# A change to a kernel

A Trainium2 kernel in raw Bass. Each change is traced through the code before it is run; then its result is given, and at the end why.

## The inputs

From the reference program:

~~~python
D_MODEL = 1024
BATCH = 1
SEQ = 512
DEPTH = 2
GRID_W = 64
CTX_LEN = 256
N_Q_HEADS = 8
N_KV_HEADS = 2
HEAD_DIM = 64
ATTN_WIDTH = N_Q_HEADS * HEAD_DIM
KV_WIDTH = N_KV_HEADS * HEAD_DIM
Q_BLOCK = 128
ROPE_THETA = 10000.0
POOL_WINDOWS = (2, 4, 8, 16)
N_POOL_GROUPS = 4
POOL_GROUP_DIM = 128
POOL_WIDTH = N_POOL_GROUPS * POOL_GROUP_DIM
MIX_IN_WIDTH = ATTN_WIDTH + 2 * KV_WIDTH + POOL_WIDTH
MIX_OUT_WIDTH = ATTN_WIDTH + POOL_WIDTH
CONV_WIDTH = D_MODEL
CONV_K = 3
N_EXPERTS = 16
EXPERT_FF = 1024
CAPACITY_FACTOR = 2
NORM_EPS = 1e-6
DEEPNORM_ALPHA = (2 * DEPTH) ** 0.25
DEEPNORM_BETA = (8 * DEPTH) ** -0.25
LRU_WIDTH = D_MODEL // 2
LRU_BLOCKS = 8
LRU_BLOCK = LRU_WIDTH // LRU_BLOCKS
CONV_WIDTH_2 = 4
LRU_C = 8.0
RET_HEADS = 8
RET_DIM = 64
RET_WIDTH = RET_HEADS * RET_DIM
RET_CHUNK = 128
RET_THETA = 10000.0
AB_IN = 2 * LRU_WIDTH + 4 * RET_WIDTH
AB_OUT = LRU_WIDTH + RET_WIDTH
NSA_HEADS = 16
NSA_KV_GROUPS = 4
NSA_HEAD_DIM = 64
CMP_LEN = 32
SLC_LEN = 64
def setup_inputs(seed=0):
    out = dict(first_inputs(seed))
    for name, value in second_inputs(seed + 1).items():
        if name != "x":
            out[name + "_2"] = value
    return out
def setup_inputs(seed=0):
    import zlib
    import numpy as np
    out = dict(_drawn_inputs(seed))
    spreads = {}
    factors = {'ctx': 8.0,
     'c_ctx': 3.017,
     'b_mod': 5.708,
     'q_norm_g': 8.0,
     'k_norm_g': 8.0,
     'pool_scale': 8.0,
     'attn_norm_2': 5.291,
     'gate_a_b_2': 8.0,
     'gate_x_b_2': 8.0,
     'cmp_pe_k_2': 64.0,
     'cmp_pe_v_2': 64.0,
     'ffn_norm_2': 5.931,
     'final_norm_2': 32.632}
    for name, (base, spread) in spreads.items():
        noise = np.random.default_rng([zlib.crc32(name.encode()), seed]).standard_normal(out[name].shape)
        drawn = base * np.exp(spread * noise) if base else spread * noise
        out[name] = __import__('jax').numpy.asarray(drawn.astype(out[name].dtype))
    for name, factor in factors.items():
        out[name] = (out[name] * factor).astype(out[name].dtype)
    return out
~~~

## The kernel

This version passes the check below. Parts that the changes do not touch are left out, as marked.

~~~python
from contextlib import ExitStack
from itertools import islice
import numpy as np
import concourse.bass as bass
from concourse import mybir
F32 = mybir.dt.float32
F32R = mybir.dt.float32r
ALU = mybir.AluOpType
ACT = mybir.ActivationFunctionType
AX = mybir.AxisListType.X
P = 128
D = 1024
S = 512
NT = S // P
NC = D // P
CTX = 256
DH = 64
E = 16
CAP = 2 * S // E
# ... lines 20 to 25 left out
HALF = 512
# ... lines 27 to 37 left out
class Lane:
# ... lines 39 to 43 left out
    def wait_ge(self, sem, value):
        if value > self.seen.get(sem.name, 0):
            self.seen[sem.name] = value
            self.eng.wait_ge(sem, value)
# ... lines 48 to 55 left out
        self.k.note(("end", stage, self.name), self.sem, self.n)
class Psum:
    def __init__(self, k, ap):
        self.k, self.ap = k, ap
        self.place = {}
        self.begin()
    def begin(self):
        self.holder, self.turn = [None] * 8, {}
    def take(self, T, job, ring=(0, 8), n=1):
        lo, hi = ring
        at = -(-self.turn.get(ring, 0) // n) * n
        self.turn[ring] = at + n
        i = lo + at % (hi - lo)
        for b in range(i, i + n):
            if self.holder[b] is not None:
                freed = self.k.every("free", *self.holder[b])
                assert freed or self.k.counting, self.holder[b]
                for sem, value in freed:
                    T.wait_ge(sem, value)
# ... lines 75 to 80 stand in the diff
class Arena:
    def __init__(self, nc, offset, words):
        self.nc, self.offset, self.words, self.at, self.made = nc, offset, words, 0, 0
    def place(self, at, shape, dtype=F32):
        n = int(np.prod(shape))
        self.made += 1
# ... lines 87 to 92 left out
    def __call__(self, *shape, dtype=F32):
        n = int(np.prod(shape))
        assert self.at + n <= self.words, (self.at, n, self.words)
# ... lines 96 to 102 left out
class Ring:
# ... lines 104 to 107 left out
    def begin(self):
        self.slots = list(range(len(self.base)))
# ... lines 110 to 127 left out
    def load_parts(self, Y, key, chunks, cols, parts):
        assert chunks * cols <= SLOT
# ... lines 130 to 136 left out
        self.count[i] = self.count.get(i, 0) + 16 * len(parts)
# ... lines 138 to 153 left out
        for key, src, _ in self.plan:
# ... lines 155 to 158 left out
        key, src, take = self.plan[i]
# ... lines 160 to 163 left out
    def hi(self, A, i):
        view, hi, lo = self.views(i)
        A.wait_ge(*self.k.at("landed", self.plan[i][0]))
        A.wait_ge(*self.k.at("unit used", self.n0 + i - 2))
        act(A, hi, view, ACT.Copy, ("unit hi", self.n0 + i))
    def lo(self, V, i):
        view, hi, lo = self.views(i)
        key = self.plan[i][0]
# ... lines 172 to 181 left out
def ts(V, out, a, s1, s2, op0, op1, *names):
    V.wait_ge(*V.last())
    if op1 is None:
        V.eng.tensor_scalar(out, a, s1, None, op0).then_inc(*V.mark(*names))
    else:
        V.eng.tensor_scalar(out, a, s1, s2, op0, op1).then_inc(*V.mark(*names))
# ... lines 188 to 202 left out
def act(A, out, in_, fn, *names, **kw):
    A.wait_ge(*A.last())
    A.eng.activation(out, in_, fn, **kw).then_inc(*A.mark(*names))
# ... lines 206 to 219 left out
def tr(T, k, out, in_, *names):
    n = in_.shape[0]
    ins = T.eng.transpose(out, in_, k.ident[0:n, 0:n])
    if names:
        ins.then_inc(*T.mark(*names))
# ... lines 225 to 259 left out
class Kernel:
# ... lines 261 to 268 left out
        self.T, self.V, self.A, self.G, self.Y = (
            Lane(self, n, self.sem(f"{n}_done")) for n in ("pe", "dve", "act", "pool", "sync"))
        self.psum = Psum(self, ctx.enter_context(nc.psum_tensor("psum", [P, 8, HALF], F32))[:, :, :])
        ring = sbuf("weight_ring", [P, N_SLOTS, SLOT])
# ... lines 273 to 282 left out
        place = self.arena.place
        self.unit_region = low
        self.unit_bufs = [[place(low + (2 * i + j) * UNIT, [UNIT], F32R) for j in range(2)] for i in range(2)]
        self.ring = Ring(self, [(ring[:, i, :], self.sem(f"slot{i}_landed")) for i in range(N_SLOTS)],
                         [(place(low + i * SLOT, [SLOT]), self.sem(f"more_slot{i}_landed")) for i in range(MORE_SLOTS)])
        self.ring.low = [nc.alloc_sbuf_tensor_at(f"ring_low{i}", [P, SLOT], F32R, offset=ring_at + 4 * i * SLOT)[:, :]
                         for i in range(N_SLOTS)]
# ... lines 290 to 296 left out
    def note(self, name, sem, value):
        if self.counting:
            self.table.setdefault(name, []).append((sem, value))
        else:
            assert (sem, value) in self.table[name], name
    def at(self, *name):
        got = self.table.get(name)
        if got is None:
            assert self.counting or name[0] == "unit used" and name[1] < 0, name
            return self.T.sem, 0
        assert len(got) == 1, name
        return got[0]
# ... lines 309 to 314 left out
        if key not in self.load_sems:
# ... lines 316 to 320 left out
def rows(w, c0, c1, n0, n1):
# ... lines 322 to 346 left out
def feature_bank(k, T, units, i, j, x, job, last, ring=(0, 8), chunk=None):
    hi, lo = units.ready(T, i)
    s = slice(j * P, (j + 1) * P)
    bank = k.psum.take(T, job, ring)
# ... lines 351 to 357 left out
def feature_pe(k, T, units, x, job, chunk=None):
    at = 0
# ... lines 360 to 364 left out
def token_pe(k, T, units, tiles, job, width, total, ring=(0, 8), between=None):
    banks = []
    c0 = 0
    for i in range(len(units)):
        hi, lo = units.ready(T, i)
# ... lines 370 to 396 left out
    def act(self, A):
        k, m = self.k, self.mods[0]
        A.wait_ge(*k.at("cond zero"))
        A.wait_ge(*k.at("loaded", "cond"))
        for i in range(2):
            act(A, m["cond"][:, :, i], m["raw"][:, i, :], ACT.Silu, ("cond", i))
# ... lines 403 to 406 left out
        self.k, self.layer, self.m, self.ring = k, layer, m, ring
        self.key = ("mod", layer)
# ... lines 409 to 417 left out
    def products(self, T, j, ring=None):
# ... lines 419 to 422 left out
        bank = k.psum.take(T, (*self.key, j), ring or self.ring)
# ... lines 424 to 430 left out
    def sums(self, T, i, ring=None):
# ... lines 432 to 434 left out
        bank = k.psum.take(T, (*self.key, "sum", i), ring or self.ring)
# ... lines 436 to 439 left out
    def part_out(self, lane, j, before=None):
# ... lines 441 to 452 left out
        bank = k.psum.of((*self.key, "sum", i)).rearrange("p (n g r) -> p n r g", n=4, g=4)
# ... lines 454 to 522 left out
def spread_pe(k, T, key, diag, ring=(0, 7)):
    for half in range(2):
        T.wait_ge(*k.at("diag", key))
        T.wait_ge(*k.at("ones"))
        bank = k.psum.take(T, (key, "spread", half), ring)
# ... lines 528 to 530 left out
class PostNorm(Nothing):
    alone, reader = False, None
    def __init__(self, k, key, gate_cols, gain_name, bias_name, layer):
        self.k, self.key, self.gate_cols, self.layer = k, key, gate_cols, layer
        self.names = gain_name, bias_name
        self.gain, self.bias = k.arena(D), k.arena(D)
# ... lines 537 to 554 left out
        job = (self.key, "out", t, half)
# ... lines 556 to 560 left out
    def z_of(self, t, half=None):
        z = self.z[:, t % self.z.shape[1], :]
        return z if half is None else z[:, half * HALF:(half + 1) * HALF]
# ... lines 564 to 569 left out
    def stats(self, V, t):
        k = self.k
        b = t % 2
        if t >= self.z.shape[1]:
            V.wait_ge(*k.at("full", self.reader, "turn", t - self.z.shape[1], 1))
        for half in range(2):
# ... lines 576 to 586 left out
    def gained(self, V, t):
        k = self.k
        V.wait_ge(*k.at(self.key, "norm", t))
# ... lines 590 to 594 left out
    def norm_act(self, A, t):
# ... lines 596 to 599 left out
        A.wait_ge(*k.at(self.key, "shift", t))
# ... lines 601 to 603 left out
    def norm_pool(self, G, t):
        k = self.k
        if t < NT - 1:
            G.wait_ge(*k.at(self.key, "gained", t))
            G.wait_ge(*G.last())
            G.eng.tensor_tensor(k.h[:, t, :], k.h[:, t, :], self.bias, ALU.add).then_inc(*G.mark((self.key, "h", t)))
class SumNorm(PostNorm):
    def __init__(self, k, key, memory, gain_name, bias_name, layer):
        self.k, self.key, self.layer = k, key, layer
        self.names = gain_name, bias_name
        self.gain, self.bias, self.z = memory.gain, memory.bias, memory.z
        self.st, self.mv, self.r = memory.st, memory.mv, memory.r
    def combine(self, V, t, half):
        job = (self.key, "out", t, half)
        V.wait_ge(*self.k.at("full", *job))
        return self.k.psum.of(job)
    def norms_dve(self, V, after=None):
# ... lines 621 to 633 left out
        for half in range(2):
# ... lines 635 to 638 left out
    for half in range(2):
        k.ring.load(Y, (key, half), rows(w, 0, NC, half * HALF, (half + 1) * HALF))
def project_out_tile(k, T, key, xT, t, ring=(0, 7)):
    for half in range(2):
        T.wait_ge(*k.at("landed", (key, half)))
        w = k.ring.pieces[(key, half)]
        job = (key, "out", t, half)
        bank = k.psum.take(T, job, ring)
# ... lines 647 to 652 left out
    def __init__(self, k, key, before, m, w, xT, gain, bias, layer, heads=False, rest=None):
        self.k, self.key, self.before, self.w, self.xT, self.heads = k, key, before, w, xT, heads
        self.norm = PostNorm(k, key, m["cols"][:, 16:24, 0], gain, bias, layer)
# ... lines 656 to 662 left out
        for half in range(2):
# ... lines 664 to 684 left out
    def act(self, A):
        self.k.fence(A, self.before)
        self.norm.spread(A, 0)
        for t in range(NT):
            if t == NT - 1:
                self.norm.norm_act(A, t)
            if t:
                for q in range(2 if t < NT - 1 else 1):
                    self.next.turned_out(A, t - 1, q)
            if t < NT - 1:
                self.norm.norm_act(A, t)
            if 0 < t < NT - 1:
                self.next.split_act(A, t - 1)
        A.end(self.key)
        self.next.turned_out(A, NT - 1, 0)
        for t in (NT - 2, NT - 1):
            self.next.split_act(A, t)
# ... lines 702 to 723 left out
def rotate(V, x0, x1, out0, out1, cos, sin, tmp, shape, read=(), done=()):
    n, heads, half = shape
# ... lines 726 to 743 left out
class AttnInputs(Nothing):
    KEY = "attn in"
    KV, FILL, TURN, Q = (0, 3), (2, 4), (0, 2), (4, 8)
# ... lines 747 to 760 left out
        self.half = k.arena.place(cat + 6 * S, (2, HALF))
# ... lines 762 to 804 left out
    def pe(self, T):
# ... lines 806 to 822 left out
        banks = [k.psum.take(T, ("q", "in", h), self.Q, 2) for h in range(2)]
# ... lines 824 to 857 left out
        for half in range(2):
# ... lines 859 to 896 left out
        at = 0 if what == "k" else 16 + 16 * what[1]
        return self.st[:, at:at + n]
    def root(self, A, what, n):
        s = self.stat(what, n)
        A.wait_ge(*self.k.at("mean square", what))
# ... lines 902 to 907 left out
        for half in range(2):
# ... lines 909 to 961 left out
    def turn(self, V, x, t0, tiles, heads, *names):
# ... lines 963 to 968 left out
class Attention(Nothing):
    KEY = "attention"
# ... lines 971 to 976 left out
        k.arena.at = inputs.heads_end
# ... lines 978 to 1033 left out
        for i, bank, at, n0, n1 in ((0, 0, 0, 0, 512), (1, 1, 256, 0, 256), (1, 2, 0, 256, self.N), (0, 1, 0, 512, self.N)):
# ... lines 1035 to 1053 left out
    def turned(self, lane, n, i, k0):
        k = self.k
        g, t = self.steps[n]
        job = ("pt", n, i, k0)
        lane.wait_ge(*k.at("full", *job))
        if n >= 2:
            lane.wait_ge(*k.at("turned used", n - 2))
        PT = self.PT[n % 2]
        if k0 == 0:
            evac(lane, PT[:, i, 0:4, :], k.psum.of(job).rearrange("p (a b) -> p a b", a=4), ("free", *job))
        else:
            evac(lane, PT[:, :, 4:6, :], k.psum.of(job).rearrange("p (h a b) -> p h a b", h=2, a=2), ("free", *job))
# ... lines 1066 to 1068 left out
        for job in ((n, 0, 0), (n, 0, 4), (n, 1, 0)):
# ... lines 1070 to 1072 left out
        bank = k.psum.of(("values", g))
# ... lines 1074 to 1082 left out
    def act(self, A):
        k = self.k
        k.fence(A, AttnInputs.KEY)
        last = len(self.steps)
        for n in range(last + 3):
            if 2 <= n < last + 2:
                self.turned(A, n - 2, 0, 0)
            if n < last:
                b = n % self.BUFS
                A.wait_ge(*k.at("max", n))
                if n >= self.BUFS:
                    A.wait_ge(*k.at("full", "pt", n - self.BUFS, 1, 0))
                for i in range(2):
                    act(A, self.prob[:, b, i, :], self.score_view(n)[:, i, :], ACT.Exp,
                        *([("exp", n), ("free", "scores", n)] if i else []),
                        bias=self.neg[:, b, i:i + 1], scale=1.0, accum_out=self.sum[:, b, i:i + 1])
            if self.last_of_group(n - 3):
                g = self.steps[n - 3][0]
                A.wait_ge(*k.at("full", "values", g))
                act(A, self.m["catT"][:, g, :], k.psum.of(("values", g)), ACT.Copy, ("free", "values", g))
            if (g := self.pool_step(n - 1)) is not None:
                A.wait_ge(*k.at("full", "p out", g))
                act(A, self.m["catT"][:, 4 + g, :], k.psum.of(("p out", g)), ACT.Copy, ("free", "p out", g),
                    scale=self.p_scale[:, g:g + 1])
            if 2 <= n < last + 2:
                self.turned(A, n - 2, 1, 0)
            self.filler.step_act(A, n)
        A.end(self.KEY)
# ... lines 1111 to 1132 left out
def feature_major_pe(k, T, key, src, ready):
    for wait in ready:
        T.wait_ge(*wait)
    for c in range(NC):
        job = (key, "turn", c)
        bank = k.psum.take(T, job)
        for t in range(NT):
            tr(T, k, bank[:, t * P:(t + 1) * P], src[:, t, c * P:(c + 1) * P], *([("full", *job)] if t == NT - 1 else []))
class ShortConv(Nothing):
    KEY = "conv"
    def __init__(self, k, m, experts):
        self.k, self.m, self.experts, self.before = k, m, experts, experts.end_key
# ... lines 1145 to 1147 left out
        k.arena.at = experts.work_at
        self.taps = k.arena(3, NC)
        self.tmp = k.arena(4, S)
        self.c_sb, self.z = k.arena(2, S), k.arena(2, S + 2)
        assert k.arena.at <= experts.cols_at
        self.norm = experts.norm
        self.gain, self.bias, self.scale, self.shift = (k.arena.place(experts.cols_at + 8 * i, (NC,)) for i in range(4))
        w = k.dram["w_conv_in"]
        plans = [column_units(("conv_in", part), w, part * D, (part + 1) * D) for part in (1, 2, 0)]
        self.units = Units(k, [u for three in zip(*plans) for u in three])
        k.arena.at = top
    def sync(self, Y):
        self.units.load(Y)
    def pool(self, G):
        self.k.fence(G, self.before)
        self.k.loads(G, "conv_taps", [(self.taps, self.k.dram["conv_w_cols"])])
# ... lines 1164 to 1191 stand in the diff
        for n in range(len(self.units)):
            if n + 1 < len(self.units):
                self.units.hi(A, n + 1)
            if n % 3 == 2:
                for j in range(2):
                    i = 2 * (n // 3) + j
                    A.wait_ge(*k.at("full", "conv", "c", i))
                    if i >= 2:
                        A.wait_ge(*k.at("free", "conv", "x", i - 2))
                    act(A, self.c_sb[:, j, :], k.psum.of(("conv", "c", i)), ACT.Copy, ("free", "conv", "c", i))
        A.end(self.KEY)
    def scales(self, V):
        k, cols = self.k, self.m["cols"]
        V.wait_ge(*k.at("loaded", "conv_norm"))
        tt(V, self.scale, self.gain, cols[:, 8:16, 0], ALU.mult)
        tt(V, self.shift, self.bias, cols[:, 8:16, 0], ALU.mult)
        tt(V, self.shift, self.shift, cols[:, 0:8, 0], ALU.add, ("conv scales",))
    def load_norm(self, G):
        d = self.k.dram
        self.k.loads(G, "conv_norm", [(v, d[n][0, :].rearrange("(c p) -> p c", p=P))
# ... lines 1212 to 1222 stand in the diff
        self.units.lo(V, 0)
        self.shifted(V, 0)
        for c in range(NC):
            if c % 2 == 0 and c + 2 < NC:
                self.shifted(V, c + 2)
            V.wait_ge(*k.at("conv u hi", c))
            tt(V, self.uT[1][:, c, :], self.tmp[:, c % 4, :], self.uT[0][:, c, :].bitcast(F32), ALU.subtract, ("conv u", c))
        fill(V, self.z, 0.0)
        V.wait_ge(*k.at("loaded", "conv_taps"))
        for n in range(len(self.units)):
# ... lines 1233 to 1237 left out
            if n < NT:
                self.norm.gained(V, n)
        V.end(self.KEY)
    def gate(self, V, i):
        k, b = self.k, i % 2
        z, y = self.z, self.yT[:, i, :]
        V.wait_ge(*k.at("free", "conv", "c", i))
        V.wait_ge(*k.at("full", "conv", "x", i))
        tt(V, z[:, b, 1:S + 1], self.c_sb[:, b, :], k.psum.of(("conv", "x", i)), ALU.mult, ("free", "conv", "x", i))
        ts(V, y, z[:, b, 0:S], self.taps[:, 0, i:i + 1], None, ALU.mult, None)
        stt(V, y, z[:, b, 1:S + 1], self.taps[:, 1, i:i + 1], y, ALU.mult, ALU.add)
        stt(V, y, z[:, b, 2:S + 2], self.taps[:, 2, i:i + 1], y, ALU.mult, ALU.add)
        V.wait_ge(*k.at("full", "conv", "b", i))
        tt(V, y, y, k.psum.of(("conv", "b", i)), ALU.mult, ("free", "conv", "b", i))
class Experts(Nothing):
# ... lines 1253 to 1255 left out
    conv = None
    ROUTING = (0, 3)
    def __init__(self, k, layer, m, before, rest=None):
        self.k, self.layer, self.before, self.rest = k, layer, before, rest
        self.key = ("experts", layer)
        self.end_key = f"scatter{layer}"
        cols = m["cols"]
        self.shift, self.scale, self.gate_cols = cols[:, 24:32, 0], cols[:, 32:40, 0], cols[:, 40:48, 0]
        place, at = k.arena.place, k.arena.at
        self.xeT = place(at, (E // 2, NC, P))
        self.high = place(at, (E // 2, NC, P), F32R)
# ... lines 1267 to 1269 left out
        low = at + NC * E * CAP
        small = low + 2 * D + 64
        self.aff, self.rank, self.slot_gate, self.mx, self.best = (
            place(small, (NT, E)), place(small + 64, (NT, E)), place(small + 128, (E,)), place(small + 144, (NT,)),
# ... lines 1274 to 1283 left out
        self.gain, self.bias, self.z = place(parts + NT * D, (D,)), place(parts + NT * D + D, (D,)), place(onehot, (4, D))
        work = self.work_at = onehot + 2 * NT * HALF
        self.cols_at = work + 5 * D
        self.uT, self.router = place(work, (2, NC, P)), place(work + 2 * D, (NC, E))
# ... lines 1288 to 1291 left out
        assert self.cols_at + 4 * NC <= k.arena.words
        self.norm = SumNorm(k, self.end_key, self, "ln_ffn_g", "ln_ffn_b", layer)
        self.after = self.source = None
    def low_of(self, pair):
        return self.low[min(pair // 2, 2)][:, pair % 2 if pair < 4 else pair - 4, :]
    def order(self):
        jobs = [(t, half) for t in range(NT) for half in range(2)]
        for e in range(E):
            yield "up", e
            if e == 0:
                yield "rows", 1
                yield "flip", 0
                yield "gates", (0, 0)
                yield "turned", 1
            if e == 2:
                yield "gates", (0, 1)
            if e in (3, 5):
                yield "rows", (e + 1) // 2
                yield "gates", (0, (e + 1) // 2)
            yield from (("gather", c) for c in range(NC) if self.BESIDE[c] == e)
            if e in (3, 5):
                yield "turned", (e + 1) // 2
            if e:
                yield "down", e - 1
            if e:
                yield "flip", e
            if e in (7, 8):
                yield from (("slots", t) for t in (2 * e - 14, 2 * e - 13))
            if e == 8:
                yield from (("gates", (1, pr)) for pr in range(4))
            if 9 <= e <= 12:
# ... lines 1323 to 1328 stand in the diff
        yield from (("back", (2, *j)) for j in jobs)
    def turn_pe(self, T, t):
        k, key = self.k, self.key
        T.wait_ge(*k.at(self.before, "norm", t))
        for q in range(2):
            job = (key, "turn", t, q)
            bank = k.psum.take(T, job, (0, 7))
            for i in range(4):
                tr(T, k, bank[:, i * P:(i + 1) * P], self.source.z_of(t)[:, long_chunk(4 * q + i)], *([("full", *job)] if i == 3 else []))
    def fused_dve(self, V):
        k = self.k
        gain, bias = self.norm_cols
        V.wait_ge(*k.at("loaded", f"router{self.layer}"))
        tt(V, self.turned_scale, gain, self.scale, ALU.mult)
        tt(V, self.turned_shift, bias, self.scale, ALU.mult)
        tt(V, self.turned_shift, self.turned_shift, self.shift, ALU.add, (self.key, "fused"))
    def logits_pe(self, T, t):
        k, key = self.k, self.key
# ... lines 1347 to 1349 left out
        bank = k.psum.of((key, "logits"))
        for q in range(2):
            T.wait_ge(*k.at("free", key, "turn", t, q))
        for c in range(NC):
            mm(T, bank[:, t * E:(t + 1) * E], self.uT[:, t % 2, c, :], self.router[:, c, :], c == 0, c == NC - 1,
               *([(key, "logits", t)] if c == NC - 1 else []))
    def turned_out(self, lane, t, q):
        k, key = self.k, self.key
        if t >= 2:
            lane.wait_ge(*k.at(key, "logits", t - 2))
        job = (key, "turn", t, q)
        lane.wait_ge(*k.at(key, "fused"))
        lane.wait_ge(*k.at("full", *job))
        for i in range(4):
# ... lines 1364 to 1366 left out
            if lane.name == "act":
                act(lane, out, x, ACT.Identity, *names, scale=self.turned_scale[:, c:c + 1], bias=self.turned_shift[:, c:c + 1])
            else:
                ts(lane, out, x, self.turned_scale[:, c:c + 1], self.turned_shift[:, c:c + 1], ALU.mult, ALU.add, *names)
# ... lines 1371 to 1374 left out
        k, key = self.k, self.key
        hi = self.h_parts[0][:, t, :]
# ... lines 1377 to 1380 left out
    def pool_loads(self, G):
# ... lines 1382 to 1387 left out
        k.loads(G, f"ones{self.layer}", [(self.ones[0:E, :], d["ones"])])
    def sync(self, Y):
# ... lines 1390 to 1393 left out
        for what, e in self.order():
            given = {("down", 0): MORE_SLOTS + 1, ("down", 1): MORE_SLOTS, ("down", 4): MORE_SLOTS - 1}.get((what, e))
            if given:
                k.ring.drop(len(k.ring.base) + given)
            for name in {"up": ("w_exp_gate", "w_exp_up"), "down": ("w_exp_down",)}.get(what, ()):
# ... lines 1399 to 1401 left out
    def pe(self, T):
        k, key = self.k, self.key
        T.wait_ge(*k.at(key, "aff"))
        bank = k.psum.take(T, (key, "affT"), self.ROUTING)
        for t in range(NT):
            tr(T, k, bank[0:E, t * P:(t + 1) * P], self.aff[:, t, :], *([("full", key, "affT")] if t == NT - 1 else []))
        spread_pe(k, T, self.end_key, self.diag, self.ROUTING)
        if self.rest:
            self.rest.rest_pe(T)
        T.wait_ge(*k.at(key, "ranks"))
        bank = k.psum.take(T, (key, "rank"), self.ROUTING)
        for t in range(NT):
            tr(T, k, bank[:, t * E:(t + 1) * E], self.work[0:E, t * P:(t + 1) * P],
               *([("full", key, "rank")] if t == NT - 1 else []))
        self.rows_pe(T, 0)
# ... lines 1417 to 1423 stand in the diff
    def act(self, A):
        k, key = self.k, self.key
        A.wait_ge(*k.at(key, "logits less max"))
        act(A, self.aff, self.aff, ACT.Exp, (key, "exp"))
        A.wait_ge(*k.at("full", self.before, "out", NT - 1, 1))
        for c in range(NC):
            act(A, self.diag[:, c, :], k.ident, ACT.Copy, *([("diag", self.end_key)] if c == NC - 1 else []),
                scale=self.gate_cols[:, c:c + 1])
        if self.rest:
            self.rest.rest_act(A)
        for half in range(2):
            A.wait_ge(*k.at("full", self.end_key, "spread", half))
            act(A, self.row[:, half * HALF:(half + 1) * HALF], k.psum.of((self.end_key, "spread", half)), ACT.Copy,
                ("free", self.end_key, "spread", half))
        self.rows_act(A, 0)
        self.turned_act(A, 0)
        for what, e in self.order():
            {"slots": self.slots_act, "up": self.up_act, "flip": self.flip_act, "rows": self.rows_act, "turned": self.turned_act}.get(what, self.nothing)(A, e)
        self.down_act(A, E - 1)
        after = self.after
        for t in range(NT):
# ... lines 1445 to 1450 stand in the diff
            after.square(A, 1)
            after.square(A, 2)
            after.units.hi(A, 0)
            after.root(A, 1, 3)
            after.square(A, 3)
            after.root(A, 3, 4)
            after.chunks_act(A)
            after.units.hi(A, 1)
        A.end(self.end_key)
    def nothing(self, lane, e):
        pass
    def dve(self, V):
        k, key = self.k, self.key
        mx, aff = self.mx, self.aff
        V.wait_ge(*k.at(key, "logits", NT - 1))
        logits = k.psum.of((key, "logits"))[:, 0:NT * E].rearrange("p (t e) -> p t e", e=E)
        reduce(V, mx, logits, ALU.max)
        tt(V, aff, logits, mx.unsqueeze(2).to_broadcast([P, NT, E]), ALU.subtract, ("free", key, "logits"), (key, "logits less max"))
# ... lines 1469 to 1471 left out
        tt(V, aff, aff, mx.unsqueeze(2).to_broadcast([P, NT, E]), ALU.mult, (key, "aff"))
        V.wait_ge(*k.at("full", key, "affT"))
        affT, work, best = self.affT[0:E, :], self.work[0:E, :], self.best[0:E, :]
        copy(V, affT, k.psum.of((key, "affT"))[0:E, :], ("free", key, "affT"))
# ... lines 1476 to 1482 left out
        ts(V, work, work, 0.0, None, ALU.is_lt, None)
        V.wait_ge(*k.at("loaded", f"ones{self.layer}"))
        V.wait_ge(*V.last())
        V.eng.tensor_tensor_scan(affT, self.ones[0:E, :], work, 0.0, ALU.mult, ALU.add).then_inc(*V.mark())
        tt(V, work, work, affT, ALU.mult, (key, "ranks"))
        V.wait_ge(*k.at("full", key, "rank"))
        copy(V, self.rank, k.psum.of((key, "rank"))[:, 0:NT * E].rearrange("p (t e) -> p t e", e=E), ("free", key, "rank"))
# ... lines 1490 to 1495 left out
        for t in range(NT):
            self.is_slot(V, 0, t, 2, E // 2)
        for t in range(NT):
            self.is_slot(V, 1, t, 0, E // 2)
        for what, e in self.order():
            {"slots": self.slots_dve, "up": self.up_dve, "down": self.down_dve, "gates": self.gates_dve, "rows": self.rows_dve, "turned": self.turned_dve,
             "gather": self.gather_dve, "back": self.back_dve}.get(what, self.nothing)(V, e)
        after = self.after
        self.norm.norms_dve(V, after)
# ... lines 1505 to 1511 left out
        V.end(self.end_key)
    def pool(self, G):
        k = self.k
        G.wait_ge(*k.at(self.end_key, "back", 0, NT - 1, 1))
        if self.conv:
            self.conv.load_norm(G)
        G.wait_ge(*k.at(self.end_key, "back", 1, NT - 1, 1))
        self.norm.pool_loads(G)
        if self.after:
            k.loads(G, "norm_gains", k.norm_gains)
            G.wait_ge(*k.at("loaded", f"{self.end_key}_gain"))
            for t in range(NT):
                self.norm.norm_pool(G, t)
        G.end(self.end_key)
# ... lines 1526 to 1530 left out
    def rows_pe(self, T, p):
        k, key = self.k, self.key
        own = slice(p * P, (p + 1) * P)
        for half in range(2):
            job = (key, "rows", p, half)
# ... lines 1536 to 1544 left out
    def turned_pe(self, T, p):
        k, key = self.k, self.key
        for half in range(2):
            T.wait_ge(*k.at("free", key, "rows", p, half))
# ... lines 1549 to 1554 left out
        job = (self.key, "rows", p, half)
# ... lines 1556 to 1565 left out
        job = (self.key, "pair", p, 0)
# ... lines 1567 to 1570 left out
    def turned_dve(self, V, p):
        k = self.k
        job = (self.key, "pair", p, 1)
        V.wait_ge(*k.at("full", *job))
        for i in range(4):
            c = 4 + i
            ts(V, self.xeT[:, p, c, :], k.psum.of(job)[:, i * P:(i + 1) * P], self.scale[:, c:c + 1],
               self.shift[:, c:c + 1], ALU.mult, ALU.add, *([("free", *job)] if i == 3 else []))
    def gather_dve(self, V, c):
        k = self.k
        job = (self.key, "gather", c)
        V.wait_ge(*k.at("full", *job))
        ts(V, self.xeT[:, 4:8, c, :], k.psum.of(job).rearrange("p (a n) -> p a n", a=4), self.scale[:, c:c + 1],
           self.shift[:, c:c + 1], ALU.mult, ALU.add, ("free", *job))
    def gather_pe(self, T, c):
        k = self.k
        job = (self.key, "gather", c)
        bank = k.psum.take(T, job)
# ... lines 1589 to 1595 left out
        k, key = self.k, self.key
        g, pr = job
        bank = k.psum.take(T, (key, "gates", *job))
# ... lines 1599 to 1604 left out
        k, key = self.k, self.key
# ... lines 1606 to 1609 left out
    def slots_pe(self, T, t):
        k, key = self.k, self.key
        for g in range(2):
            T.wait_ge(*k.at("free", key, "gather", NC - 1))
            job = (key, "slots", t, g)
            bank = k.psum.take(T, job)
            for i in range(4):
                tr(T, k, bank[:, i * P:(i + 1) * P], self.onehot[g][:, t, i * P:(i + 1) * P].bitcast(F32),
# ... lines 1618 to 1620 left out
        job = (self.key, "slots", t, g)
# ... lines 1622 to 1628 left out
    def up_pe(self, T, e):
        k, key = self.k, self.key
        for q in (range(2) if e in (0, 2, 4, 6) else ()):
            T.wait_ge(*k.at("free", key, "pair", e // 2, q))
        for c in (range(NC) if e == 8 else ()):
            T.wait_ge(*k.at("free", key, "gather", c))
# ... lines 1635 to 1649 left out
        k, key = self.k, self.key
# ... lines 1651 to 1655 left out
        k, key, b = self.k, self.key, e % 2
# ... lines 1657 to 1662 left out
    def flip_pe(self, T, e):
        k, key, b = self.k, self.key, e % 2
        T.wait_ge(*k.at(key, "hidden", e))
        bank = k.psum.take(T, (key, "hid", e))
        for i in range(4):
            tr(T, k, bank[:, i * P:(i + 1) * P], self.hid[:, b, i:HALF:4],
               *([("full", key, "hid", e)] if i == 3 else []))
    def down_pe(self, T, e):
        k, key, b = self.k, self.key, e % 2
        T.wait_ge(*k.at("free", key, "hid", e))
        bank = k.psum.take(T, (key, "down", e))
        for c in range(NC):
            piece = (key, "w_exp_down", e, c // 4)
            T.wait_ge(*k.at("landed", piece))
            x = self.hidT[:, b, c % 4, 64 * (c // 4):64 * (c // 4) + 64]
            for half in range(2):
                names = []
                if half and c % 4 == 3:
                    names.append(("weights used", piece))
                if half and c == NC - 1:
                    names.append(("full", key, "down", e))
# ... lines 1684 to 1687 left out
        hi = self.high[q, pair]
        lo, y = [x.rearrange("p (c n) -> p c n", c=NC) for x in (self.low_of(pair)[q, :], self.y[q, :])]
        return hi, lo, y, self.slot_gate[q, e:e + 1]
    def flip_act(self, A, e):
        k, key = self.k, self.key
        A.wait_ge(*k.at("full", key, "hid", e))
        if e >= 2:
            A.wait_ge(*k.at("full", key, "down", e - 2))
# ... lines 1696 to 1698 left out
    def down_act(self, A, e):
        k, key = self.k, self.key
        hi, lo, y, gate = self.y_parts(e)
        if e == E - 1:
            for half in range(2):
                s = slice(4 * half, 4 * half + 4)
                A.wait_ge(*k.at(key, "y", e, half))
                act(A, hi[:, s], y[:, s], ACT.Copy, (key, "y hi", e, half), scale=gate)
            return
        A.wait_ge(*k.at("free", key, "down", e))
        act(A, hi, y, ACT.Copy, (key, "y hi", e), scale=gate)
    def down_dve(self, V, e):
        k, key = self.k, self.key
        q = slice(64 * (e % 2), 64 * (e % 2) + 64)
        V.wait_ge(*k.at("full", key, "down", e))
        for half in range(2):
            V.wait_ge(*k.at("free", self.end_key, "spread", half))
            rows_, cols = slice(64 * half, 64 * half + 64), slice(half * HALF, (half + 1) * HALF)
            tt(V, self.y[q, cols], k.psum.of((key, "down", e))[rows_, :], self.row[rows_, cols], ALU.mult, (key, "y", e, half),
               *([("free", key, "down", e)] if half else []))
        hi, lo, y, gate = self.y_parts(e)
        if e == E - 1:
# ... lines 1721 to 1727 left out
    def back_pe(self, T, job):
        k = self.k
        i, t, half = job
        p0, p1 = self.PARTS[i]
        T.wait_ge(*k.at(self.key, "y split", 2 * p1 - 1, *([half] if p1 == E // 2 else [])))
# ... lines 1733 to 1735 left out
        name = (self.end_key, "out", t, half) if last else (self.end_key, "part", *job)
        if last and 2 * t + half >= self.AHEAD:
            self.plus_pe(T, (t, half))
        bank = k.psum.of(name) if last else k.psum.take(T, name)
        for pair in range(p0, p1):
            s = self.slotsT[:, pair, t * P:(t + 1) * P]
# ... lines 1742 to 1747 stand in the diff
        T.wait_ge(*k.at(self.end_key, "back", 1, t, half))
        bank = k.psum.take(T, (self.end_key, "out", t, half))
        mm(T, bank, k.ident, k.h[:, t, half * HALF:(half + 1) * HALF], True, False)
    def back_dve(self, V, job):
        k = self.k
        i, t, half = job
        if i == len(self.PARTS) - 1:
            return
        name = (self.end_key, "part", *job)
        hv = k.h[:, t, half * HALF:(half + 1) * HALF]
        V.wait_ge(*k.at("full", *name))
        if i == 0:
            stt(V, hv, hv, ALPHA, k.psum.of(name), ALU.mult, ALU.add, ("free", *name), (self.end_key, "back", *job))
        else:
            tt(V, hv, hv, k.psum.of(name), ALU.add, ("free", *name), (self.end_key, "back", *job))
class Normed:
    def __init__(self, k, key, gain_cols, dst, before, units, scratch, ring=(0, 8)):
        self.k, self.key, self.dst, self.before, self.units, self.ring = k, key, dst, before, units, ring
# ... lines 1766 to 1779 left out
    def diagonals(self, V, t0, t1):
# ... lines 1781 to 1783 left out
        for t in range(t0, t1):
            ts(V, self.diag[:, t, :], k.ident, self.r[:, t:t + 1], None, ALU.mult, None, (self.key, "diag", t))
    def turned(self, T, out, t, c, *names):
        mm(T, out, self.k.h[:, t, c * P:(c + 1) * P], self.diag[:, t, :], True, True, *names)
# ... lines 1788 to 1792 left out
    def turn_pe(self, T, t):
        k = self.k
        T.wait_ge(*k.at(self.key, "diag", t))
        for q in range(2):
            job = (self.key, "turn", t, q)
# ... lines 1798 to 1808 left out
    def hi(self, A, t):
        k = self.k
        A.wait_ge(*k.at("loaded", "norm_gains"))
        for c in range(NC):
            job = (self.key, "turn", t, c // 4)
            A.wait_ge(*k.at("full", *job))
            act(A, self.dst[0][:, c, t * P:(t + 1) * P], k.psum.of(job)[:, c % 4 * P:(c % 4 + 1) * P], ACT.Copy,
                (self.key, "hi", t, c), scale=self.gain[:, c:c + 1])
# ... lines 1817 to 1824 left out
    def lo(self, V, t):
        k = self.k
        V.wait_ge(*k.at("loaded", "norm_gains"))
        for c in range(NC):
            job, s = (self.key, "turn", t, c // 4), slice(t * P, (t + 1) * P)
# ... lines 1830 to 1835 left out
    def chunks_pe(self, T):
        k = self.k
        banks = [k.psum.take(T, (self.key, "turn", c)) for c in range(NC)]
        for t in range(NT):
            T.wait_ge(*k.at(self.key, "diag", t))
            for c in range(NC):
                self.turned(T, banks[c][:, t * P:(t + 1) * P], t, c, *([("full", self.key, "turn", c)] if t == NT - 1 else []))
    def chunks_act(self, A):
        k = self.k
        A.wait_ge(*k.at("loaded", "norm_gains"))
        for c in range(NC):
            A.wait_ge(*k.at("full", self.key, "turn", c))
# ... lines 1848 to 1875 left out
    def __init__(self, k, key, before, w, xT, pairs=False):
        self.k, self.key, self.before, self.w, self.xT, self.pairs = k, key, before, w, xT, pairs
        self.after = None
# ... lines 1879 to 1905 left out
    def act(self, A):
        self.k.fence(A, self.before)
        self.after.units.hi(A, 0)
        for t in range(NT):
            self.after.tile_act(A, t)
        A.end(self.key)
# ... lines 1912 to 1988 left out
    def act(self, A):
        self.k.fence(A, self.before)
        self.input_hi(A, 1)
        for i in range(4):
            self.weights_hi(A, i)
        self.input_hi(A, 2)
        self.input_hi(A, 3)
        for i in range(4, 8):
            self.weights_hi(A, i)
        self.input_hi(A, 0)
        self.after.units.hi(A, 0)
        for t in range(NT):
            self.after.tile_act(A, t)
        A.end(self.key)
class Swiglu(Nothing):
    GROUP = 12
    def __init__(self, k, layer, before, ring):
# ... lines 2006 to 2014 left out
        for f0 in range(0, NF, self.GROUP):
# ... lines 2016 to 2018 left out
            down = [Units(k, chunk_units(("w2", layer, half), w2, f0, f1, half * HALF, (half + 1) * HALF)) for half in range(2)]
# ... lines 2020 to 2047 left out
    def act(self, A):
        self.k.fence(A, self.before)
        todo = islice(self.all_units(), 2, None)
        before = None
        for f0, f1, up, down in self.groups:
            for n in range(len(up)):
                if f0 or n:
                    self.next_hi(A, todo)
                if n % 2:
                    for b in range(2):
                        self.gate_act(A, f0, n, b, before)
            for half in range(2):
                for i in range(len(down[half])):
                    self.next_hi(A, todo)
            before = (self.key, "out", f0, 1, NT - 1)
        self.after.tail_act(A)
        A.end(self.key)
# ... lines 2065 to 2133 left out
class Recurrent(Nothing):
    KEY = "ab_out"
    QKVG = ("q", "k", "v", "g")
    LOW, HIGH = (0, 4), (4, 8)
# ... lines 2138 to 2202 left out
    def unit_pe(self, T, name, i):
        k, u = self.k, self.units[name]
        hi, lo = u.ready(T, i)
        banks = k.psum.of(("ret", name)) if i else k.psum.take(T, ("ret", name), self.HIGH if name in "qv" else self.LOW, 4)
# ... lines 2207 to 2220 left out
    def gates_pe(self, T, j):
        k = self.k
        T.wait_ge(*k.at("loaded", "lru"))
        T.wait_ge(*k.at("lru conv", j))
# ... lines 2225 to 2229 left out
    def turned_pe(self, T, name, src, ring):
# ... lines 2231 to 2356 left out
    def act(self, A):
        k = self.k
        k.fence(A, self.before)
        for phase in range(-2, 12):
# ... lines 2361 to 2376 left out
            if phase in (3, 4):
                for j in (2 * phase - 6, 2 * phase - 5):
                    for what, gb, dst in (("r", self.ga_b, self.r), ("i", self.gx_b, self.i)):
                        A.wait_ge(*k.at("full", "lru", what, j))
# ... lines 2381 to 2578 left out
class SparseInputs(Nothing):
# ... lines 2580 to 2672 left out
    def turned_pe(self, T, name):
# ... lines 2674 to 2711 left out
    def act(self, A):
        k = self.k
        k.fence(A, self.before_key)
        u = self.units
        u["q0"].hi(A, 0)
        for j in (0, 2):
            self.cmp_copy(A, j)
        u["q0"].hi(A, 1)
        u["q1"].hi(A, 0)
        self.copies(A, "q0")
        u["q1"].hi(A, 1)
        for i in range(2):
            A.wait_ge(*k.at("cmp bias", i))
            A.wait_ge(*k.at("nsa g zero"))
            act(A, self.g_sb[:, i, 0:2 * N_CMP].rearrange("p (g n) -> p g n", g=2), self.compressed(i)[:, :, 0:N_CMP],
                ACT.Gelu_apprx_tanh, ("free", "cmp up", i), bias=self.bias[:, i:i + 1])
        u["s"].hi(A, 0)
        self.copies(A, "q1")
        u["s"].hi(A, 1)
        self.turned_act(A, "q0")
        u["w"].hi(A, 0)
        self.copies(A, "s")
        u["w"].hi(A, 1)
        self.turned_act(A, "q1")
        u["g"].hi(A, 0)
        self.copies(A, "w")
        u["g"].hi(A, 1)
        A.wait_ge(*k.at("full", "nsa", "g"))
        for t in range(NT):
            A.wait_ge(*k.at("full", "nsa", "s", "turned", t))
        act(A, self.gatesT, k.psum.of(("nsa", "g"))[0:48, :], ACT.Sigmoid, ("free", "nsa", "g"), ("nsa gates",))
        A.wait_ge(*k.at("full", "nsa g turned"))
        act(A, self.gates, k.psum.of(("nsa g turned",))[:, 0:NT * 48].rearrange("p (t n) -> p t n", t=NT), ACT.Copy,
            ("free", "nsa g turned"))
        A.end(self.KEY)
# ... lines 2747 to 2814 left out
    def compress_dve(self, V, i):
        k = self.k
        places = [(slice(32 * j, 32 * j + N_CMP), self.vc[:, j, :]) for j in range(4)] if i else [(slice(0, N_CMP), self.cmp_tm)]
        for p in range(2):
            V.wait_ge(*k.at("full", "cmp down", i, p))
# ... lines 2820 to 2827 left out
class SparseAttention(Nothing):
# ... lines 2829 to 2953 left out
    def turned(self, lane, n, p):
        k = self.k
        t, a, branch, r, heads = self.units[n]
        lane.wait_ge(*k.at("full", "nsa pt", n, p))
        bank = k.psum.of(("nsa pt", n, p))
        if branch == 0:
            if t >= 2:
                lane.wait_ge(*k.at("nsa cmp used", t - 2, 1))
            evac(lane, self.PTc[:, t % 2, :], bank, ("free", "nsa pt", n, p))
            return
        before = n - self.BUFS
        if before >= 0 and self.units[before][2] == 0:
            before -= 1
        if before >= 0:
            lane.wait_ge(*k.at("nsa used", before))
        w = heads * self.width(n)
        evac(lane, self.PT[:, n % self.BUFS, p, 0:w], bank[:, 0:w], ("free", "nsa pt", n, p))
# ... lines 2971 to 2975 left out
    def act(self, A):
        k = self.k
        k.fence(A, SparseInputs.KEY)
        last = len(self.units)
        for n in range(last + 4):
            if n >= 4 and self.last(n - 4):
                self.values_out(A, *self.units[n - 4][:2])
            if n < last:
                self.exps(A, n)
            if 2 <= n < last + 2:
                self.turned(A, n - 2, 0)
                if self.late(n - 2):
                    self.turned(A, n - 2, 1)
        A.end(self.KEY)
# ... lines 2990 to 2992 left out
    def exps(self, A, n):
# ... lines 2994 to 3005 left out
        for p in range(2):
            for h in range(heads):
                m = p * heads + h
                act(A, pr[:, m, :], sc[:, p, h, :], ACT.Exp,
                    *([("nsa exp", n), ("free", "nsa s", n)] if m == 2 * heads - 1 else []),
                    bias=self.neg[:, b, m:m + 1], scale=1.0, accum_out=self.sum[:, b, m:m + 1])
# ... lines 3012 to 3106 left out
def plan(k, out):
# ... lines 3108 to 3129 left out
    for layer, m in enumerate(mods):
        k.arena.at = base
        if layer:
            conv = ShortConv(k, m, experts)
# ... lines 3134 to 3231 left out
~~~

## The check

Each version is built for the chip and then run in the instruction-level simulator with its race detector on. The run must end, and the outputs must be finite and agree with the reference within bounds. A version can fail by a data race, a semaphore race, a deadlock, NaN or inf, wrong values, a read of memory that it has not written, or a refusal by the build. The simulator fills memory that was never written with NaN and refuses most reads of bytes that still belong to an earlier tile.

## Change 1, to the kernel above

~~~diff
--- before.py
+++ after.py
@@ -75,6 +75,9 @@
             self.holder[b] = job
         self.place[job] = (i, n)
         return self.of(job)
+    def begin_at(self, bank, ring=(0, 8)):
+        at = self.turn.get(ring, 0)
+        self.turn[ring] = at + (bank - at) % (ring[1] - ring[0])
     def of(self, job):
         i, n = self.place[job]
         return self.ap[:, i, :] if n == 1 else self.ap[:, i:i + n, :]
@@ -1164,28 +1167,37 @@
         G.end(self.KEY)
     def pe(self, T):
         k = self.k
-        banks = [k.psum.take(T, (self.KEY, "turn", c)) for c in range(NC)]
         for t in range(NT):
             T.wait_ge(*k.at(self.before, "norm", t))
-            for c in range(NC):
-                tr(T, k, banks[c][:, t * P:(t + 1) * P], self.norm.z_of(t)[:, c * P:(c + 1) * P],
-                   *([("full", self.KEY, "turn", c)] if t == NT - 1 else []))
+            for q in range(2):
+                bank = k.psum.take(T, (self.KEY, "turn", t, q))
+                for i in range(4):
+                    c = 4 * q + i
+                    tr(T, k, bank[:, i * P:(i + 1) * P], self.norm.z_of(t)[:, c * P:(c + 1) * P],
+                       *([("full", self.KEY, "turn", q)] if t == NT - 1 and i == 3 else []))
         for n in range(len(self.units)):
             for j in range(2):
                 feature_bank(k, T, self.units, n, j, self.uT, ("conv", "cxb"[n % 3], 2 * (n // 3) + j), j == 1,
                              chunk=("conv u",) if n == j == 0 else None)
         T.end(self.KEY)
+    def turned(self, c):
+        banks = [self.k.psum.place[self.KEY, "turn", t, c // 4][0] for t in range(NT)]
+        assert banks == list(range(c // 4, 2 * NT, 2)), banks
+        return self.k.psum.ap[:, c // 4:2 * NT:2, c % 4 * P:(c % 4 + 1) * P]
+    def turned_free(self, c):
+        return [("free", self.KEY, "turn", t, c // 4) for t in range(NT)] if c % 4 >= 2 else []
+    def first_act(self, A):
+        A.wait_ge(*self.k.at("end", self.before, "pe"))
+        self.units.hi(A, 0)
     def act(self, A):
         k = self.k
-        A.wait_ge(*k.at("end", self.before, "pe"))
-        self.units.hi(A, 0)
         A.wait_ge(*k.at("conv scales"))
         for c in range(0, NC, 2):
-            A.wait_ge(*k.at("full", self.KEY, "turn", c + 1))
+            A.wait_ge(*k.at("full", self.KEY, "turn", c // 4))
             if c >= 4:
                 A.wait_ge(*k.at("conv u", c - 3))
-            act(A, self.tmp[:, (c + 1) % 4, :], k.psum.of((self.KEY, "turn", c + 1)), ACT.Identity,
-                ("free", self.KEY, "turn", c + 1), ("conv shifted", c + 1), scale=self.scale[:, c + 1:c + 2], bias=self.shift[:, c + 1:c + 2])
+            act(A, self.tmp[:, (c + 1) % 4, :].rearrange("p (t n) -> p t n", t=NT), self.turned(c + 1), ACT.Identity,
+                *self.turned_free(c + 1), ("conv shifted", c + 1), scale=self.scale[:, c + 1:c + 2], bias=self.shift[:, c + 1:c + 2])
             for i in (c, c + 1):
                 A.wait_ge(*k.at("conv shifted", i))
                 act(A, self.uT[0][:, i, :], self.tmp[:, i % 4, :], ACT.Copy, ("conv u hi", i))
@@ -1212,11 +1224,11 @@
                                       for v, n in ((self.gain, "ln_ffn_g"), (self.bias, "ln_ffn_b"))], allow_slow_non_contiguous=True)
     def shifted(self, V, c):
         k = self.k
-        V.wait_ge(*k.at("full", self.KEY, "turn", c))
+        V.wait_ge(*k.at("full", self.KEY, "turn", c // 4))
         if c >= 4:
             V.wait_ge(*k.at("conv u hi", c - 4))
-        ts(V, self.tmp[:, c % 4, :], k.psum.of((self.KEY, "turn", c)), self.scale[:, c:c + 1], self.shift[:, c:c + 1], ALU.mult, ALU.add,
-           ("free", self.KEY, "turn", c), ("conv shifted", c))
+        ts(V, self.tmp[:, c % 4, :].rearrange("p (t n) -> p t n", t=NT), self.turned(c), self.scale[:, c:c + 1], self.shift[:, c:c + 1],
+           ALU.mult, ALU.add, *self.turned_free(c), ("conv shifted", c))
     def dve(self, V):
         k = self.k
         self.scales(V)
@@ -1323,6 +1335,7 @@
                 yield from (("back", (0, *j)) for j in jobs[2 * (e - 9):2 * (e - 8)])
             if e in (13, 14):
                 yield from (("back", (1, *j)) for j in jobs[4 * (e - 13):4 * (e - 12)])
+        yield "banks", 7
         yield from (("plus", j) for j in jobs[:2])
         yield "down", E - 1
         yield from (("plus", j) for j in jobs[2:self.AHEAD])
@@ -1417,7 +1430,8 @@
         self.turned_pe(T, 0)
         for what, e in self.order():
             {"slots": self.slots_pe, "up": self.up_pe, "down": self.down_pe, "gates": self.gates_pe, "flip": self.flip_pe,
-             "rows": self.rows_pe, "turned": self.turned_pe, "gather": self.gather_pe, "plus": self.plus_pe, "back": self.back_pe}[what](T, e)
+             "rows": self.rows_pe, "turned": self.turned_pe, "gather": self.gather_pe, "plus": self.plus_pe, "back": self.back_pe,
+             "banks": self.banks_pe}[what](T, e)
         T.end(self.end_key)
         if self.after:
             self.after.chunks_pe(T)
@@ -1445,6 +1459,8 @@
             if after and t == NT - 1:
                 A.wait_ge(*k.at("end", self.end_key, "pe"))
                 after.square(A, 0)
+            if self.conv and t == NT - 1:
+                self.conv.first_act(A)
             self.norm.norm_act(A, t)
         if after:
             after.root(A, 0, 1)
@@ -1742,6 +1758,8 @@
             end = pair == p1 - 1
             mm(T, bank, s, self.high[:, pair, 4 * half:4 * half + 4, :], pair == p0 and not last, False)
             mm(T, bank, s, self.low_of(pair)[:, half * HALF:(half + 1) * HALF], False, end, *([("full", *name)] if end else []))
+    def banks_pe(self, T, bank):
+        self.k.psum.begin_at(bank)
     def plus_pe(self, T, job):
         k = self.k
         t, half = job
~~~

### Trace

1. Hunks in order.
- `Psum.begin_at(bank, ring)` moves a ring's turn counter and takes nothing.
- `ShortConv.pe` drops eight jobs `("conv","turn",c)`, one bank per chunk. It now has eight jobs `("conv","turn",t,q)`, one bank per token tile and half. The "full" names become `("full","conv","turn",q)`.
- `turned(c)` is a view over four banks, and `turned_free(c)` gives the free names.
- `first_act` holds the wait on the experts' PE end and `units.hi(A, 0)`. Both leave `ShortConv.act`.
- The ACT and DVE shift reads take `[P, 4, 128]` from PSUM into a `tmp` row rearranged to the same shape.
- `Experts.order` yields `("banks", 7)`, and `Experts.pe` dispatches it to `banks_pe`.
- `Experts.act` calls `conv.first_act` before `norm_act(3)`.

2. Bank arithmetic. `begin_at(7)` adds `(7 - at) % 8`, so the next full-ring take gives bank 7. The takes that follow in `order` are: out(0,0) 7, out(0,1) 0, down 15 1, out(1,0) 2, out(1,1) 3, out(2,0) 4, out(2,1) 5, out(3,0) 6, out(3,1) 7.
- `AHEAD` is not printed. It only decides whether a plus comes before or inside `back_pe`, which calls `plus_pe` once for the remaining jobs and otherwise uses `psum.of`. The order of takes is the same.
- That is nine takes, so the next one is bank 0. The conv takes are then t=0: 0,1; t=1: 2,3; t=2: 4,5; t=3: 6,7. `turned(0)` asserts `[0,2,4,6]` and `turned(4)` asserts `[1,3,5,7]`. Both hold.

3. Does any lane with no banks handler break on "banks"? ACT and DVE use `.get(what, ...nothing)`. `sync` prints `.get(what, ())` for its loads. PE has the entry. No lane breaks on it.

4. Can the skipped banks deadlock the experts' tail? Plus (0,0) takes bank 7, and `take` waits for `every("free", holder)`. The possible holders are earlier jobs such as up 15, down 14, hid 15 or a back part. Their frees come from ACT or DVE work placed earlier in the same `order`; `flip_act(15)`, for example, waits for `full hid 15` and `full down 13`. None needs a later PE job. The ninth take reuses out(0,0)'s bank, and nine consecutive takes on eight banks did that before the change too. Its free comes from the norm on ACT. `stats` has its extra wait only if `t >= self.z.shape[1]`, and z has four tiles here. No cycle appears.

5. Conv transposes against their previous holders. At t=0 the holders are out(0,1) and down 15, at t=1 out(1,*), at t=2 out(2,*) and at t=3 out(3,*). Each `take` waits for the holder's free. PE also waits for `norm t` before reading `z_of(t)`. Tile 0 can be transposed into banks 0 and 1 while DVE still reads 6 and 7. These are different banks.

6. Does `("full","conv","turn",q)` cover all four banks of q? The mark is on t=3, i=3. For q=0 that is bank 6, after the transposes into banks 0, 2 and 4. The Trainium skill's TensorE page states that matmuls start and complete in program order, and a PE transpose is one, so the increment covers them. The name is noted once per q, so `at`'s `len(got) == 1` holds. While PE then writes bank 7 (q=1), readers of q=0 use only even banks.

7. Frees. `turned_free` is non-empty for c%4 of 2 or 3. For q=0, DVE reads c=0,2 and marks at c=2, while ACT reads c=1,3 and marks at c=3. For q=1 the marks are at c=6 and c=7. Each name gets two notes, one per lane. `take` uses `every` and waits for each pair, and no `at` looks these names up. `ts` and `act` begin with a wait on their lane's `last()`, so the last reader's mark covers the earlier reader. All four tiles' names sit on one increment, and the last read touches all four banks.

8. First feature banks. Unit 0, j=0 takes bank 0 and waits for shifts 2 and 3. Unit 0, j=1 takes bank 1 and waits for shifts 6 and 7. ACT shift 7 waits `conv u` 3. DVE `shifted(6)` waits `conv u hi` 2. Neither needs a feature product, and units hi 0 and lo 0 are issued before the shifts. The later takes at banks 2 to 5 wait for the same shifts. PE starts j=1 later than before, with no cycle.

9. `tmp` rows. ACT c=4 writes row 5%4=1 after `conv u` 1, the last reader of that row. DVE `shifted(4)` writes row 0 after `conv u hi` 0, and its own earlier read for `conv u` 0 comes first in program order, with `last()` waits between. These waits are unchanged. c=4 now waits for full q=1 through `c // 4`, which is the right half.

10. Operand shape. `self.ap[:, 0:8:2, 0:128]` is partition, four banks at a step of 1024 words, then 128 columns. `1:8:2` also counts four. Dim 0 remains the partition. The Advanced Details page says that one instruction may read several PSUM banks, and both engines may read PSUM. The output `tmp[:, r, :]` splits 512 as 4x128, so token t*128+n lands in its place. Transposed chunk c sits at `c % 4 * P` in bank 2t+c//4, as written with c=4q+i. Values agree.

11. Do ACT and DVE now share a bank? Yes. DVE `shifted(0)` and ACT shift 1 both wait for `full turn 0` and both read banks 0, 2, 4, 6, at disjoint columns. Before, they read the banks of chunks c and c+1. The PSUM page warns that unordered ScalarE and VectorE reads of one bank and quadrant raise `PSUM_COLLISION` on silicon, reads against reads included. No wait separates these two. In the check, though, the run is a simulator with a race detector, and two reads do not conflict over bytes. Whether its bank rule includes read pairs is not printed. The passing code bears on it: `Normed.hi` reads four chunks of one bank on ACT, waits for "full", and carries no "free" name. The freeing reader must be elsewhere, plausibly `lo`, whose body is left out. This remains the main risk.

12. `first_act`. It waits for `("end", experts.end_key, "pe")`, so every expert weight read by PE is finished before `units.hi` writes the unit buffers that overlay the extra ring slots. `hi` itself waits for the unit's landing and for "unit used". Does PE's end need `norm_act(3)`? PE's last take needs the free from ACT's norm 0, and ACT norms 0 to 2 are already issued. The `after` branch places the same wait at the same point. `ShortConv.sync` prints no fence, so the landing does not wait for ACT's norm.

13. Does the earlier `hi(0)` meet DVE's stats of tile 3? Stats touch PSUM and small scratch. z lies at `onehot`, above the expert arena start, and the units use `unit_region`. The exact places of `st` and `r` are left out; nothing printed puts them in that region. `self.conv` is already used by `Experts.pool`, so it exists under that name.

14. Effect on the other layer: `begin_at` also runs there, and `chunks_pe` then takes banks 0 to 7. Readers use `psum.of`, and every take waits for its holder.

15. Weighing. Bank numbers, fulls, frees, shapes and the moved conversion all close. The riskiest new access is the ACT and DVE read of the same four banks. Its byte safety is closed by `A.wait_ge(*k.at("full", self.KEY, "turn", c // 4))`, the matching DVE wait and the two-lane frees, while its bank sharing is closed by no line. A pass is forecast, with a bank conflict report as the main alternative.

Verdict before the run: it passes the check (chance of passing: 77 in 100).

### Result

The version failed with a data race.

~~~text
PsumBankConflict: PSUM bank conflict (core 0): DVE READ(psum) and the earlier Activation READ(psum) both use PSUM bank 0, partitions 0-31, and nothing orders them: the earlier instruction is Activation instruction #270 and engine DVE is only synchronized with Activation instructions through #269.
Prior Instruction I-17633 : ACT Activation wait:S[act_done]>=269 out=[dt.float32@scratch91_142_set+512:[[2048, 128], [1, 512]]] in=[dt.float32@psum_set+128:[[4096, 128], [1024, 4], [1, 128]], dt.float32@scratch97_148_set+1:[[8, 128], [1, 1]], dt.float32@scratch96_147_set+1:[[8, 128], [1, 1]], 0] func=ActivationFunctionType.Identity  update:S[act_done]++1
Current Instruction I-13629 : DVE TensorScalarPtr wait:S[dve_done]>=448 out=[dt.float32@scratch91_142_set:[[2048, 128], [1, 512]]] in=[dt.float32@psum_set:[[4096, 128], [1024, 4], [1, 128]], dt.float32@scratch96_147_set:[[8, 128], [1, 1]], dt.float32@scratch97_148_set:[[8, 128], [1, 1]]] op0=AluOpType.mult reverse0=False op1=AluOpType.add reverse1=False apply_transpose=False is_tensor_scalar_addr=False is_scalar_tensor_tensor=False is_tensor_tensor_scan=False negate_second_output=False  update:S[dve_done]++1
~~~

## Trying a fix

Step 11 found this fault: Activation #270 is ACT shift 1, at `psum_set+128`, and the DVE instruction is `shifted(0)`, at `psum_set`. DVE is synchronized only through #269. This repair orders the shifts within each half, in both directions; the `("conv shifted", c)` names supply that.

~~~diff
--- before.py
+++ after.py
@@ -1197,4 +1197,5 @@
             if c >= 4:
                 A.wait_ge(*k.at("conv u", c - 3))
+            A.wait_ge(*k.at("conv shifted", c))
             act(A, self.tmp[:, (c + 1) % 4, :].rearrange("p (t n) -> p t n", t=NT), self.turned(c + 1), ACT.Identity,
                 *self.turned_free(c + 1), ("conv shifted", c + 1), scale=self.scale[:, c + 1:c + 2], bias=self.shift[:, c + 1:c + 2])
@@ -1228,4 +1229,6 @@
         if c >= 4:
             V.wait_ge(*k.at("conv u hi", c - 4))
+        if c % 4:
+            V.wait_ge(*k.at("conv shifted", c - 1))
         ts(V, self.tmp[:, c % 4, :].rearrange("p (t n) -> p t n", t=NT), self.turned(c), self.scale[:, c:c + 1], self.shift[:, c:c + 1],
            ALU.mult, ALU.add, *self.turned_free(c), ("conv shifted", c))
~~~

Shifts 0, 1, 2, 3 now run in a chain on the even banks, and 4, 5, 6, 7 on the odd ones; the two halves share no bank. Each new wait names a shift that the other lane issues without needing the waiting one, so no cycle forms. The main risk is a fault that this stop hid, in the moved `units.hi(A, 0)` or in later bank use, where some lines are left out. Chance of passing: 85 in 100.

The patched version passed the check.

The pass confirms that the two added waits order every ACT and DVE shift read that shares a bank, and that the moved `units.hi(A, 0)` and the bank turns hold in the simulator; the patched version was not run on a chip. The waits cure the fault. They give up the overlap of the two lanes' shifts within a half; giving each half's shifts to one lane would be another place to mend. Neither hunk was tested alone.

## Why change 1 failed

The deciding rule is on the Trainium skill's PSUM page: two engines on one bank and quadrant at once raise `PSUM_COLLISION`, reads against reads included, and colliding reads mostly get wrong data. Before the change each chunk had a bank of its own, so the two lanes' shifts never met in one. A chip would be harmed whenever the reads overlap in time; that was not run.

The trace in hindsight. Step 11 set its own finding aside: "two reads do not conflict over bytes". It left open whether the bank rule of the check covers two reads, and leaned on the bytes being disjoint. The run shows that the check counts them. `turned` with `c // 4`, beside the two waits on `"full"`, was enough to decide the case.

The support drawn from `Normed.hi` was also unsound. It shows one engine's reads and guesses at the body of `lo`, so it cannot show that unordered reads of two engines pass.

Step 15 then wrote that the bank sharing "is closed by no line" and still forecast a pass. An unclosed access under a stated rule is the finding.

Step 8 adds that "PE starts j=1 later than before". The new waits do not show that. The product for j=0 comes first on PE and needs every chunk of `uT`, and the last of those chunks are made after shifts 6 and 7, so the wait for these two shifts holds nothing back at j=1.

Steps 2 and 10 hold in their counts. Step 5 used bank separation for PE against DVE; the same test on ACT against DVE would have given the verdict.

To carry over. When a change packs data that two engines access into shared PSUM banks, list for each bank and quadrant the engines that read or write it and the wait that orders them. Disjoint columns and read-only access do not excuse a missing order in the same bank and quadrant.
